# A change to a kernel

A Trainium2 kernel in raw Bass. Each change is traced through the code before it is run; then its result is given, and at the end why.

## The inputs

From the reference program:

~~~python
D_MODEL = 1024
BATCH = 1
SEQ = 512
DEPTH = 1
HEAD_DIM = 64
N_FOX_HEADS = 8
N_SB_HEADS = 8
FOX_WIDTH = N_FOX_HEADS * HEAD_DIM
SB_WIDTH = N_SB_HEADS * HEAD_DIM
MIX_WIDTH = FOX_WIDTH + SB_WIDTH
IN_COLS = 3 * FOX_WIDTH + 3 * SB_WIDTH + N_FOX_HEADS
Q_BLOCK = 128
N_MEM = 256
N_MEM_HEADS = 4
MEM_HEAD_DIM = D_MODEL // N_MEM_HEADS
D_FF = ((8 * D_MODEL // 3 + 255) // 256) * 256
CONV_WIDTH = 3
EPS = 1e-6
DEPTH_2 = 2
CHUNK = 64
N_A = DEPTH_2 // 2
N_B = DEPTH_2 - N_A
GMLP_BLOCK = 128
GATE_DIM = 2 * D_MODEL
A_GROUPS = 8
A_GROUP_DIM = GATE_DIM // A_GROUPS
B_HEADS = 8
QK_NOPE = 128
QK_ROPE = 64
V_HEAD = 128
Q_LORA = 384
KV_LORA = 256
ROPE_THETA = 10000.0
D_FF_2 = 4 * D_MODEL
_drawn_inputs = setup_inputs
def setup_inputs(seed=0):
    out = dict(first_inputs(seed))
    for name, value in second_inputs(seed + 1).items():
        if name != "x":
            out[name + "_2"] = value
    return out
def setup_inputs(seed=0):
    import zlib
    import numpy as np
    out = dict(_drawn_inputs(seed))
    spreads = {}
    factors = {'fox_out_g': 4.748,
     'sb_out_g': 4.637,
     'xattn_norm_g': 8.0,
     'mem_norm_g': 8.0,
     'ffn_norm_g': 4.35,
     'conv_b': 4.477,
     'a_ln_v_g_2': 4.817,
     'a_ln_v_b_2': 8.0,
     'b_q_norm_g_2': 8.0,
     'kv_src_norm_g_2': 4.44,
     'kv_a_norm_g_2': 3.653}
    for name, (base, spread) in spreads.items():
        noise = np.random.default_rng([zlib.crc32(name.encode()), seed]).standard_normal(out[name].shape)
        drawn = base * np.exp(spread * noise) if base else spread * noise
        out[name] = __import__('jax').numpy.asarray(drawn.astype(out[name].dtype))
    for name, factor in factors.items():
        out[name] = (out[name] * factor).astype(out[name].dtype)
    return out
~~~

## The kernel

This version passes the check below. Parts that the changes do not touch are left out, as marked.

~~~python
from contextlib import ExitStack, contextmanager
import numpy as np
import concourse.bass as bass
from concourse import mybir
F32 = mybir.dt.float32
F32R = mybir.dt.float32r
I32 = mybir.dt.int32
ALU = mybir.AluOpType
ACT = mybir.ActivationFunctionType
AX = mybir.AxisListType
P = 128
S = 512
D = 1024
KT = D // P
TT = S // P
NMEM = 256
MT = NMEM // P
# ... lines 18 to 24 left out
NOPE, ROPE, VH = 128, 64, 128
# ... lines 26 to 30 left out
COLS = 256
GRAN = 256
VECTORS = [
# ... lines 34 to 39 left out
COLUMN = {}
# ... lines 41 to 43 left out
        COLUMN[_name] = _at
        _at += _rows
NVEC = _at
# ... lines 47 to 49 left out
    def at(self, value):
        return value if self.reg is None else self.reg * self.per + value
# ... lines 52 to 61 left out
def weight_stream(w):
# ... lines 63 to 67 left out
    def rows(name, granule, stride=0):
# ... lines 69 to 89 left out
    def kv_heads(c):
        v = w["kv_w_b_2"].rearrange("(k p) n -> p k n", p=P)
        return SLOT, 8, lambda raw, i: [(raw.rearrange("p (k n) -> p k n", k=2), v[:, :, 1024 * c:1024 * c + 1024])], 0
    def mlp(up, down):
        u = lambda g, s=0: columns(up, COLS * g, stride=s)
        d = lambda g, s=0: rows(down, g, stride=s)
        return [u(0), u(1), ("loop", 7, [d(0, 4), u(2, 512), d(1, 4), u(3, 512)]), d(14), d(15)]
# ... lines 97 to 105 stand in the diff
                [columns("w_mkv", COLS * c, tiles=1) for c in range(4, 8)])
    out += [rows("w_out", c) for c in range(4)]
    out += [columns("w_mq", COLS * c) for c in range(4)] + [rows("w_mo", c) for c in range(4)]
    out += [g(0), v(0), g(1), v(1), ("loop", 4, [d(0, 4), g(2, 512), v(2, 512), d(1, 4), g(3, 512), v(3, 512)]),
            d(8), g(10), v(10), d(9), d(10)]
    out += [columns("a_w_in_2", GATE + COLS * c) for c in range(8)]
    out += [("tiles", 4)] + [columns("a_w_in_2", COLS * c) for c in range(8)]
    out += [("tiles", 2)]
    for c in range(8):
        out += [("tiles", 2)] * (c < 7) + [rows("a_w_out_2", c)]
    out += mlp("w1_0", "w2_0")
    out += [columns("b_w_q_a_2", 0), columns("b_w_q_a_2", 256, n=128, tiles=1)]
# ... lines 118 to 122 left out
def build(nc, w, out, stop=99):
    x_in, mem_in = w["x"], w["mem"]
    freq = nc.inline_tensor(np.tile((np.float32(10000.0) ** (-np.arange(0, ROPE, 2, dtype=np.float32)
                                    / np.float32(ROPE))).astype(np.float32), 4).reshape(P, 1), name="inv_freq")
    with ExitStack() as ctx:
        def sb(name, shape, dt=F32):
            return ctx.enter_context(nc.sbuf_tensor(name, shape, dt))
        def sem(name):
            return ctx.enter_context(nc.semaphore(name))
# ... lines 132 to 135 left out
        h_hi = sb("h_hi", [P, KT, S], F32R)
        h_lo = sb("h_lo", [P, KT, S], F32R)
        g_hi = sb("g_hi", [P, 4, S], F32R)
        g_lo = sb("g_lo", [P, 4, S], F32R)
        vec = sb("vec", [P, NVEC])
        ident = sb("ident", [P, P])
        ones = sb("ones", [P, P])
# ... lines 143 to 145 left out
        rstd = sb("rstd", [P, 3, S])
        rstd_col = sb("rstd_col", [P, 12])
        small = sb("small", [P, 48])
        biases = sb("biases", [P, 2, P])
        arena = sb("arena", [P, 21504])
        def at(start, *shape):
            n = int(np.prod(shape))
            v = arena[:, start:start + n]
# ... lines 154 to 164 stand in the diff
        mem_k, mem_v = at(12288, KT, NMEM), at(14336, MT, D)
        mem_q = at(0, KT, S)
# ... lines 167 to 173 stand in the diff
        bs_all, ws_t, ws_sum, ws_stage = at(16384, 8, P), at(17408, 8, P), at(18432, 8, P), at(8192, 8, P)
        lat_q, lat_kv, lat_sq = at(0, 3, S), at(1536, 2, S), at(4096, 5, S)
        mla_q, mla_k, mla_v, mla_qr = at(0, 8, S), at(4096, 8, S), at(8192, TT, 1024), at(12288, 8, S)
        rope_k, rope_t = at(18432, S), at(18944, S)
        ang, turns, pos_i = at(20480, S), at(20992, S), at(6656, S)
        rope_a, rope_b = at(20480, S), at(20992, S)
        y_final, out_stage = at(4096, KT, S), at(8192, TT, D)
# ... lines 181 to 186 stand in the diff
        tile_bank, s_bank, pt_bank, o_bank = bank[0:4], bank[4:6], bank[6], bank[7]
# ... lines 188 to 194 stand in the diff
        consts = sem("consts")
        w_loaded = [sem("w_loaded0"), sem("w_loaded1")]
        w_hi_done = sem("w_hi_done")
        w_split = sem("w_split")
        pool_gate = sem("pool_gate")
        act_gate = sem("act_gate")
        tile_full = sem("tile_full")
        tile_taken = sem("tile_taken")
        vec_t = sem("vec_t")
        hi_done = sem("hi_done")
        h_ready = sem("h_ready")
        g_ready = sem("g_ready")
        sq_done = sem("sq_done")
        acc_ready = sem("acc_ready")
        stat_full = sem("stat_full")
        std_done = sem("std_done")
        own = sem("own")
        act_own = sem("act_own")
        act_out = sem("act_out")
        t_made = sem("t_made")
        s_full = sem("s_full")
        s_masked = sem("s_masked")
        s_taken = sem("s_taken")
        p_ready = sem("p_ready")
        pt_full = sem("pt_full")
        pt_taken = sem("pt_taken")
        pv_done = sem("pv_done")
        o_taken = sem("o_taken")
        c_ready = sem("c_ready")
        gm_ready = sem("gm_ready")
        out_ready = sem("out_ready")
        stored = sem("stored")
# ... lines 227 to 230 left out
        def gain(name, i=0):
            c = COLUMN[name] + i
            return vec[:, bass.ds(c, 1)]
        UNITS = [(h, i) for h in range(8) for i in range(TT)]
        MEM_UNITS = [(h, i) for h in range(MEM_HEADS) for i in range(TT)]
        GROUP = {"fox": 2 * TT, "sb": 2 * TT, "mem": 2, "mla": TT}
        def keys(kind, i):
            return NMEM if kind == "mem" else P * (i + 1)
        stream = weight_stream(w)
        block = ctx.enter_context(nc.Block())
# ... lines 241 to 251 stand in the diff
                    sp.dma_start(dst, src).then_inc(w_loaded[slot], 16)
                chunk.n += 1
            for item in stream:
                if item[0] == "tiles":
                    continue
                if item[0] == "loop":
                    with loop(sp, item[1], [(chunk, len(item[2]))]) as i:
# ... lines 259 to 262 left out
            sp.wait_ge(out_ready, KT)
            sp.dma_start(out.rearrange("(t p) n -> p t n", p=P), out_stage).then_inc(stored, 16)
            sp.wait_ge(stored, 16)
        @block.gpsimd
        def _(pool):
            def in_turn(n, ins):
                ins.then_inc(consts, 1)
# ... lines 270 to 288 left out
            chunk, tile, loads = Count(), Count(), [Count(), Count()]
            ends = [0, 0]
            def split(item):
                size, tiles, parts, used = item
# ... lines 293 to 303 left out
                nc.gpsimd.tensor_tensor(hi, src, one, ALU.mult).then_inc(w_hi_done, 1)
                chunk.n += 1
                pool.wait_ge(w_hi_done, chunk.at(chunk.n))
# ... lines 307 to 309 left out
            for item in stream:
                if item[0] == "tiles":
                    tile.n += item[1]
                elif item[0] == "loop":
                    each, tiles, entry = len(item[2]), sum(c[1] for c in item[2]), list(ends)
# ... lines 315 to 323 left out
        def _(pe):
            chunk, tile, h_n, g_n, stats = Count(), Count(), Count(), Count(), Count()
            unit, group = Count(), Count()
            def wait_chunk():
                pe.wait_ge(w_split, chunk.at(chunk.n + 1))
# ... lines 329 to 335 left out
            def split_sum(dst, stationary, moving, arrive=None, part=None):
                n = len(stationary)
                for k in part or range(n):
                    (a_hi, a_lo), (b_hi, b_lo) = stationary[k], moving[k]
                    if arrive is not None:
                        pe.wait_ge(h_ready, arrive + k + 1)
# ... lines 342 to 370 left out
            def back(granule, tiles=range(KT), in_h=False):
                p = granule % 2
                if tiles[0] == 0:
                    wait_chunk()
                    if in_h:
                        pe.wait_ge(h_ready, h_n.n + 2)
                        h_n.n += 2
                    else:
                        pe.wait_ge(g_ready, g_n.at(g_n.n + 2))
                        g_n.n += 2
                moving = h_tiles(2, 2 * granule) if in_h else \
                    [(g_hi[:, 2 * p + k, :], g_lo[:, 2 * p + k, :]) for k in range(2)]
                for n in tiles:
                    dst = next_bank()
# ... lines 385 to 405 stand in the diff
                    full(last)
            def attention(kind, units, scores, values, n_after=lambda s: None):
                n = len(units)
                per = GROUP[kind]
                first, first_group = unit.n, group.n
                pe.wait_ge(tile_taken, tile.n)
                for s in range(n + 3):
                    if s < n:
# ... lines 414 to 417 left out
                        scores(h, i, s_bank[u % 2][:, 0:keys(kind, i)]).then_inc(s_full, 1)
# ... lines 419 to 428 left out
                    if 0 <= s - 3 < n:
# ... lines 430 to 435 left out
                        if (s - 3) % per == per - 1:
                            group.n += 1
                    n_after(s)
                unit.n += n
            def several(ops):
                for j, (dst, a, b, first, last) in enumerate(ops):
# ... lines 442 to 456 stand in the diff
                    wait_chunk()
                dst = next_bank()[:, 0:NMEM] if quarter == 0 else tile_bank[tile.n % 4][:, 0:NMEM]
                last = split_sum(dst, w_tiles(KT, slice(P * j, P * j + P)), mem_tiles(),
# ... lines 460 to 462 left out
                if s % 8 == 7:
                    chunk.n += 1
            def mem_values_of(s):
                t, half = s % 4 // 2, s % 2
# ... lines 467 to 484 left out
                                 pt[:, P * k:P * k + P], k == 0, k == i) for k in range(i + 1)])
            by_feature(arrive=h_n.n)
            h_n.n += KT
# ... lines 488 to 496 stand in the diff
            stat(sq_fox[:, 0, :])
            for c in range(3):
                by_feature()
# ... lines 500 to 529 left out
            if stop > 2:
# ... lines 531 to 536 left out
                per = [(chunk, 6), (tile, 24), (g_n, 4)]
# ... lines 538 to 540 left out
                        by_feature()
                        by_feature()
                back(8)
                by_feature()
# ... lines 545 to 555 stand in the diff
                    by_token()
                pe.wait_ge(gm_loaded, 16 * 2)
                for half in range(2):
                    b = next_bank()
                    for g in range(4):
                        last = nc.tensor.transpose(b[:, P * g:P * g + P], ws_stage[:, 4 * half + g, :], ident[:])
                    full(last)
                for half in range(2):
# ... lines 564 to 584 left out
            def mlp():
# ... lines 586 to 597 left out
            if stop > 5:
# ... lines 599 to 607 left out
                pe.wait_ge(h_ready, h_n.n + 5)
# ... lines 609 to 645 left out
            for t in range(TT):
                for half in range(2):
                    n_out = 2 * t + half
                    if t == 0:
                        pe.wait_ge(h_ready, h_n.n + 4 * half + 4)
# ... lines 651 to 660 left out
        def _(dve):
            V = nc.vector
            tile, hi_n, g_n, h_n, mine, stats, acts, made = (Count() for _ in range(8))
            sq_n, unit, group = Count(), Count(), Count()
            def keep_order(ins):
                ins.then_inc(own, 1)
                mine.n += 1
            def settle():
                dve.wait_ge(own, mine.at(mine.n))
            def take(fn):
                dve.wait_ge(tile_full, tile.at(tile.n + 1))
                b = tile_bank[tile.n % 4]
                fn(b).then_inc(tile_taken, 1)
                tile.n += 1
            def low_half(lo, hi, src, scale, ready):
                dve.wait_ge(hi_done, hi_n.at(hi_n.n + 1))
                hi_n.n += 1
                if scale is None:
                    V.tensor_tensor(lo, src, hi.bitcast(F32), ALU.subtract).then_inc(ready, 1)
# ... lines 680 to 686 stand in the diff
                g_n.n += 1
# ... lines 688 to 695 stand in the diff
                    m = n // 2
                    ins = V.tensor_tensor(s[:, 0:m, :], s[:, 0:m, :], s[:, n - m:n, :], ALU.add)
                    n -= m
                    if n > 1:
                        keep_order(ins)
                        settle()
                ins.then_inc(acc_ready, 1)
            def finish_rstd(row, col=None):
                stats.n += 1
                dve.wait_ge(std_done, stats.n)
                ins = V.reciprocal(row, row)
                if col is not None:
                    keep_order(ins)
                    ins = V.reciprocal(col, col)
                keep_order(ins)
                settle()
            def back_tile(n):
                take(lambda b: V.tensor_tensor(x[:, n, :], b[:], x[:, n, :], ALU.add))
            def back(last=None):
                for n in range(KT):
                    back_tile(n)
                    if last and n >= 1:
                        lo_h(n - 1, last)
                if last:
                    lo_h(KT - 1, last)
            def scaled(dst, by, factor=None):
                def fn(b):
                    if factor is None:
                        return V.tensor_tensor(dst, b[:], by, ALU.mult)
                    return V.scalar_tensor_tensor(dst, b[:], factor, by, ALU.mult, ALU.mult)
                return fn
            def attention(kind, units, mask, out_group, between):
                n, per = len(units), GROUP[kind]
                first = unit.n
                for s in range(n + 4):
                    if 0 <= s - 2 < n:
# ... lines 732 to 735 left out
                        if kind == "sb":
# ... lines 737 to 741 left out
                            V.tensor_tensor(prob[:, u % 2, 0:nk], prob[:, u % 2, 0:nk],
                                            stick[:, S - nk + 1:S + 1], ALU.mult).then_inc(p_ready, 1)
                        else:
                            keep_order(V.reciprocal(row_inv[:, u % 2:u % 2 + 1], row_sum[:, u % 2:u % 2 + 1]))
                            settle()
                            V.tensor_scalar(prob[:, u % 2, 0:nk], prob[:, u % 2, 0:nk],
                                            row_inv[:, u % 2:u % 2 + 1], None, ALU.mult).then_inc(p_ready, 1)
                    between(s)
                    if s < n:
# ... lines 751 to 755 left out
                        if mask is not None:
                            ins = V.tensor_tensor(b[:, nk - P:nk], b[:, nk - P:nk], mask[:], ALU.add)
# ... lines 758 to 760 left out
                        if kind != "sb":
                            ins = V.tensor_reduce(neg_max[:, u % 2:u % 2 + 1], b[:, 0:nk], AX.X, ALU.max, negate=True)
                        ins.then_inc(s_masked, 1)
                    if 0 <= s - 3 < n and (s - 3) % per == per - 1:
                        dve.wait_ge(pv_done, first + s - 3 + 1)
                        out_group((s - 3) // per, o_bank)
                        group.n += 1
                unit.n += n
            dve.wait_ge(vec_t, 1)
# ... lines 770 to 786 stand in the diff
                def two_tokens(b):
                    for t in range(MT):
                        last = V.tensor_scalar(mem_v[:, t, COLS * c:COLS * c + COLS], b[:, COLS * t:COLS * t + COLS],
                                               rstd_col[:, 4 + t:5 + t], None, ALU.mult)
                    return last
                take(two_tokens)
# ... lines 793 to 803 left out
            def head_values():
                for c in range(2):
                    for j in range(2):
                        def two_tokens(b):
                            for half in range(2):
                                t = 2 * j + half
                                last = V.tensor_scalar(fox_v[:, t, COLS * c:COLS * c + COLS],
                                                       b[:, COLS * half:COLS * half + COLS], rstd_col[:, t:t + 1],
                                                       None, ALU.mult)
                            return last
                        take(two_tokens)
            finish_rstd(rstd[:, 0, :], rstd_col[:, 0:4])
            for n in range(8):
# ... lines 817 to 829 stand in the diff
            settle()
            keep_order(V.tensor_tensor(f_a[0:8, :], f_a[0:8, :], f_z[0:8, :], ALU.subtract))
            settle()
            V.tensor_tensor_scan(neg_c[0:8, :], one_col[0:8].to_broadcast([8, S]), f_a[0:8, :], 0.0,
                                 ALU.mult, ALU.add).then_inc(c_ready, 1)
# ... lines 835 to 838 left out
            def normed(n):
                name, row, i = ("fox_out_g", 2, n) if n < 4 else ("sb_out_g", 1, n - 4)
                V.scalar_tensor_tensor(mix_o[:, n, :], mix_o[:, n, :], gain(name, i), rstd[:, row, :],
                                       ALU.mult, ALU.mult).then_inc(t_made, 1)
# ... lines 843 to 880 left out
            if stop > 1:
# ... lines 882 to 892 left out
                attention("mem", MEM_UNITS, None, mem_group,
                          lambda s: [back_tile(2 * (s - 9) % 8 + j) for j in range(2)] if 9 <= s < 20 else None)
                for n in (6, 7):
                    back_tile(n)
# ... lines 897 to 902 stand in the diff
                    for j in range(4):
                        take(lambda b: V.tensor_tensor(conv_u[:, j, 2:], b[:], rstd[:, 0, :], ALU.mult))
                def gated(granule, g_reg=0, stride=0, between=lambda: None):
                    def w_col(name, j):
                        return gain(name, g_reg * stride + 2 * granule + (j % 2) + 22 * (j // 2))
# ... lines 908 to 914 left out
                    for j in range(4):
                        dve.wait_ge(own, mine.at(mine.n - 3 + j))
                        V.scalar_tensor_tensor(conv_y[:, j, :], conv_u[:, j, 0:S], w_col("conv_w0", j),
                                               conv_y[:, j, :], ALU.mult, ALU.add).then_inc(t_made, 1)
# ... lines 919 to 921 left out
                    dve.wait_ge(t_made, made.at(made.n))
                    lows_done()
                    for j in range(2):
                        acts.n += 1
                        dve.wait_ge(act_out, acts.at(acts.n))
                        V.tensor_tensor(t_buf[:, j, :], conv_s[:, j, :], conv_y[:, 2 + j, :], ALU.mult).then_inc(t_made, 1)
                        made.n += 1
                        between()
                    dve.wait_ge(t_made, made.at(made.n))
# ... lines 931 to 939 left out
                with loop(dve, 4, [(tile, 24), (hi_n, 4), (g_n, 4), (mine, 8), (acts, 12), (made, 12)]) as i:
                    for g in range(2):
                        gated_and_back(1 + g, i, 4)
                        take_up()
# ... lines 944 to 975 stand in the diff
                V.memset(ws_t[64:128, :, 0:64], 0.0).then_inc(gm_ready, 1)
                for half in range(2):
                    take(lambda b: V.tensor_copy(ws_sum[:, 4 * half:4 * half + 4, :], b[:].rearrange("p (g n) -> p g n", n=P)))
                acts.n += 16
                dve.wait_ge(act_out, acts.n)
                for t in range(TT):
                    for c in range(4):
                        keep_order(V.bn_stats(ln_part[:, c, :], gm_v[:, t, 512 * c:512 * c + 512]))
                    settle()
                    keep_order(V.bn_aggr(ln_mv[:, t, :], ln_part[:]))
                    settle()
# ... lines 987 to 993 stand in the diff
                settle()
                for t in range(TT):
                    ins = V.tensor_scalar(gm_v[:, t, :], gm_v[:, t, :], ln_mv[:, t, 0:1], ln_std[:, t:t + 1],
# ... lines 997 to 1003 stand in the diff
                        keep_order(V.scalar_tensor_tensor(biases[:, j, :], ws_sum[:, g, :], gain("a_ln_v_b_2", c),
                                                          bs_all[:, g, :], ALU.mult, ALU.add))
                    settle()
                    for j in range(2):
                        c = 2 * g + j
                        take(lambda b: V.scalar_tensor_tensor(
                            r_buf[:, j, :].rearrange("p (t n) -> p t n", n=P), b[:].rearrange("p (t n) -> p t n", n=P),
                            gain("a_ln_v_g_2", c), biases[:, j:j + 1, :].to_broadcast([P, TT, P]), ALU.mult, ALU.add))
# ... lines 1012 to 1014 left out
                    for j in range(2):
                        dve.wait_ge(tile_taken, tile.n - 1 + j)
                        V.tensor_tensor(t_buf[:, j, :], r_buf[:, j, :], gm_u[:, 2 * g + j, :], ALU.mult).then_inc(t_made, 1)
                        made.n += 1
                    dve.wait_ge(t_made, made.n)
# ... lines 1020 to 1026 left out
            def mlp(following):
# ... lines 1028 to 1045 left out
            if stop > 5:
# ... lines 1047 to 1073 left out
                V.tensor_scalar(ang, ang, 3.1415925, -3.1415925, ALU.min, ALU.max).then_inc(t_made, 1)
# ... lines 1075 to 1097 left out
                scale = (NOPE + ROPE) ** -0.5
# ... lines 1099 to 1129 left out
            for n in range(KT):
                if stop == 99:
                    V.scalar_tensor_tensor(y_final[:, n, :], x[:, n, :], gain("final_norm_g_2", n), rstd[:, 0, :],
                                           ALU.mult, ALU.mult).then_inc(h_ready, 1)
                else:
                    V.tensor_copy(y_final[:, n, :], x[:, n, :]).then_inc(h_ready, 1)
            for t in range(TT):
                for half in range(2):
                    dve.wait_ge(tile_full, tile.n + 1)
                    b = tile_bank[tile.n % 4]
                    V.tensor_copy(out_stage[:, t, 512 * half:512 * half + 512], b[:]).then_inc(out_ready, 1)
                    tile.n += 1
        @block.scalar
        def _(act):
# ... lines 1144 to 1154 stand in the diff
            def taken(n=1):
                tile.n += n
                act.wait_ge(tile_taken, tile.at(tile.n))
            def squares(s, n, src):
                A(s[:, n, :], src, ACT.Square).then_inc(sq_done, 1)
                sq_n.n += 1
            def high_half(dst, src, scale=1.0):
# ... lines 1162 to 1168 stand in the diff
                stats.n += 1
                act.wait_ge(stat_full, stats.n)
                ins = A(row, row_src, ACT.Sqrt, scale=1.0 / width, bias=eps_t)
                if col is not None:
                    ins = A(col, col_src, ACT.Sqrt, scale=1.0 / width, bias=eps_t)
                ins.then_inc(std_done, 1)
            def back(last=False, name=None):
                if not last:
                    tile.n += KT
                    return
                for n in range(KT):
                    taken()
                    prep(n, name)
            def hi_g(granule, from_t=True):
                for j in range(2):
                    if from_t:
                        made.n += 1
                        act.wait_ge(t_made, made.at(made.n))
                    act.sem_inc(act_gate, 1)
                    high_half(g_hi[:, 2 * (granule % 2) + j, :], t_buf[:, j, :])
            def attention(kind, units, n_after=lambda s: None, n_group=lambda g: None):
                n, per = len(units), GROUP[kind]
                first = unit.n
                for s in range(n + 4):
                    if 0 <= s - 2 < n:
# ... lines 1194 to 1199 left out
                        A(prob_t[:, u % 2, 0:nk], pt_bank[:, 0:nk], ACT.Copy).then_inc(pt_taken, 1)
                    if s < n:
# ... lines 1202 to 1208 left out
                        if kind == "sb":
                            A(dst, src, ACT.Sigmoid)
                            A(keep[:, u % 2, 0:nk], src, ACT.Sigmoid, scale=-1.0).then_inc(s_taken, 1)
                        else:
                            A(dst, src, ACT.Exp, bias=neg_max[:, u % 2:u % 2 + 1],
# ... lines 1214 to 1216 left out
                    n_after(s)
                unit.n += n
            m_hi = g_hi[:].rearrange("p a b -> p (a b)").rearrange("p (k n) -> p k n", n=NMEM)
# ... lines 1220 to 1233 stand in the diff
            act.wait_ge(act_own, 1)
            A(f_a[0:8, :], f_a[0:8, :], ACT.Exp, scale=-1.0).then_inc(act_own, 1)
            act.wait_ge(act_own, 2)
            A(f_a[0:8, :], f_a[0:8, :], ACT.Ln, bias=one_col[0:8]).then_inc(act_out, 1)
            acts.n += 1
            tile.n += 4
            def squares_of_group(s, first_tile):
                def fn(g):
                    act.wait_ge(o_taken, first_tile + g + 1)
                    if first_tile:
                        act.wait_ge(h_ready, 2 * KT + g + 1)
                    squares(s, g, mix_o[:, first_tile + g, :])
                return fn
            def fox_halves(s):
                if 4 <= s < 8:
                    made.n += 1
                    act.wait_ge(t_made, made.n)
# ... lines 1251 to 1260 left out
            for n in range(4):
                made.n += 1
                act.wait_ge(t_made, made.n)
# ... lines 1264 to 1279 left out
            if stop > 2:
                root(rstd[:, 0, :], None, stat_bank[:], None, D)
                def up(granule, g_reg=0, stride=0):
                    for j in range(4):
# ... lines 1284 to 1286 left out
                        A(conv_y[:, j, :], conv_u[:, j, 2:], ACT.Identity, scale=gain("conv_w2", c),
                          bias=gain("conv_b", c)).then_inc(act_out, 1)
                        acts.n += 1
                    made.n += 4
                    for j in range(2):
                        act.wait_ge(t_made, made.at(made.n - 3 + j))
                        A(conv_s[:, j, :], conv_y[:, j, :], ACT.Silu).then_inc(act_out, 1)
# ... lines 1294 to 1297 left out
                with loop(act, 4, [(tile, 24), (hi_n, 4), (acts, 12), (made, 12)]) as i:
# ... lines 1299 to 1301 left out
                back()
                up(10)
                if stop > 3:
# ... lines 1305 to 1318 stand in the diff
                            taken()
                            act.sem_inc(act_gate, 1)
                            v = gm_v[:, 2 * j:2 * j + 2, bass.ds(i * 512 + COLS * c, COLS)]
                            A(v, v, ACT.Gelu).then_inc(act_out, 1)
                            acts.n += 1
                tile.n += 4
                for n in range(2):
                    taken()
                made.n += 1
                act.wait_ge(t_made, made.n)
                A(ln_std, ln_std, ACT.Sqrt, bias=eps_t).then_inc(act_out, 1)
                acts.n += 1
                for n in range(16):
                    if n >= 2:
                        taken()
                    A(gm_u[:, n, :], gm_u[:, n, :], ACT.Gelu).then_inc(act_out, 1)
# ... lines 1335 to 1341 left out
            def mlp(following):
                root(rstd[:, 0, :], None, stat_bank[:], None, D)
                def up(granule):
                    for j in range(2):
# ... lines 1346 to 1348 left out
                        A(g_hi[:, 2 * (granule % 2) + j, :], r_buf[:, j, :], ACT.Square).then_inc(hi_done, 1)
# ... lines 1350 to 1360 left out
            if stop > 5:
                root(rstd[:, 0, :], None, stat_bank[:], None, D)
                taken(3)
                act.dma_start(pos_i.bitcast(I32), w["positions_2"].partition_broadcast(P)).then_inc(pos_loaded, 16)
# ... lines 1365 to 1369 left out
                act.wait_ge(t_made, made.n)
                A(rope_t[:], ang, ACT.Sin).then_inc(act_out, 1)
# ... lines 1372 to 1393 left out
            if stop > 6:
                mlp(None)
            if stop != 3:
                root(rstd[:, 0, :], None, stat_bank[:], None, D)
def kernel(**inputs):
    import concourse.bacc as bacc
    from concourse.bass_utils import run_bass_kernel_spmd
    nc = bacc.Bacc("TRN2", target_bir_lowering=False, num_devices=1)
    a = {n: np.asarray(v) for n, v in inputs.items()}
# ... lines 1403 to 1421 stand in the diff
         for n, v in arrays.items()}
    out = nc.dram_tensor("out", (1, S, D), F32, kind="ExternalOutput").ap()
    build(nc, w, out[0])
    r = run_bass_kernel_spmd(nc, [arrays], core_ids=[0])
    return r.results[0]["out"]
~~~

## The check

Each version is built for the chip and then run in the instruction-level simulator with its race detector on. The run must end, and the outputs must be finite and agree with the reference within bounds. A version can fail by a data race, a semaphore race, a deadlock, NaN or inf, wrong values, a read of memory that it has not written, or a refusal by the build. The simulator fills memory that was never written with NaN and refuses most reads of bytes that still belong to an earlier tile.

## Change 1, to the kernel above

~~~diff
--- before.py
+++ after.py
@@ -97,9 +97,10 @@
     g = lambda n, s=0: columns("w_up", COLS * n, stride=s)
     v = lambda n, s=0: columns("w_up", D_FF + COLS * n, stride=s)
     d = lambda n, s=0: rows("w_down", n, stride=s)
-    out = [("tiles", 2 * KT)]
+    out = [("tiles", KT)]
     for base in (0, 3 * HEADS * HD):
         out += [columns("w_in", base + COLS * c) for c in range(4)]
+        out += [("tiles", KT)] if base == 0 else []
         out += [columns("w_in", 6 * HEADS * HD, n=HEADS, tiles=1)] if base == 0 else []
         out += [columns("w_in", base + 1024 + COLS * c) for c in range(2)]
         out += ([columns("w_mkv", COLS * c) for c in range(4)] if base == 0 else
@@ -154,11 +155,11 @@
             if len(shape) == 2:
                 return v.rearrange("p (a b) -> p a b", b=shape[1])
             return v
-        x_stage, mem_stage = at(0, TT, D), at(4096, MT, D)
+        x_stage, mem_stage = at(0, TT, D), at(14336, MT, D)
         vec_stage = at(12288, 3, P)
         mem_t = at(19456, KT, NMEM)
         sq_mem, sq_x = at(16384, KT, NMEM), at(8192, KT, S)
-        sq = at(0, KT, S)
+        sq, sq_normed = at(0, KT, S), at(4096, KT, S)
         sq_fox = at(18432, 4, S)
         fox_q, fox_k, fox_v, mix_o = at(0, 8, S), at(4096, 4, S), at(6144, TT, S), at(8192, KT, S)
         sq_sb = mix_o[:, 0:4, :]
@@ -167,7 +168,7 @@
         prob, prob_t, keep = at(16384, 2, S), at(17408, 2, S), at(18432, 2, S)
         t_buf, r_buf = at(19456, 2, S), at(20480, 2, S)
         stick = at(20480, S + 1)
-        f_z, f_a = at(20480, S), at(20992, S)
+        f_z, f_a = at(12800, S), at(13312, S)
         neg_c = rstd[:, 2, :]
         conv_u, conv_y, conv_s = at(4096, 4, S + 2), at(6656, 4, S), at(8704, 2, S)
         gm_v, gm_u = at(0, TT, GATE), at(8192, 16, S)
@@ -181,6 +182,7 @@
         neg_max, row_sum, row_inv = small[:, 0:2], small[:, 2:4], small[:, 4:6]
         eps_t, invf, phase = small[:, 6:7], small[:, 7:8], small[:, 8:9]
         one_col, b_forget = small[:, 9:10], small[:, 10:11]
+        mix0_gain = small[:, 24:32]
         ln_mv, ln_std = small[:, 12:20].rearrange("p (t s) -> p t s", s=2), small[:, 20:24]
         ln_part = biases.rearrange("p a b -> p (a b)")[:, 0:24].rearrange("p (c s) -> p c s", s=6)
         bank = [ctx.enter_context(nc.psum_tensor(f"bank{i}", [P, S], F32)) for i in range(8)]
@@ -188,7 +190,7 @@
         col_bank, stat_bank = pt_bank, o_bank
         vec_loaded = sem("vec_loaded")
         mem_loaded = sem("mem_loaded")
-        x_loaded = sem("x_loaded")
+        x_loaded = [sem(f"x_loaded{c}") for c in range(4)]
         f_loaded = sem("f_loaded")
         gm_loaded = sem("gm_loaded")
         pos_loaded = sem("pos_loaded")
@@ -241,11 +243,15 @@
         @block.sync
         def _(sp):
             chunk, loads = Count(), [Count(), Count()]
-            sp.dma_start(mem_stage, mem_in.rearrange("(t p) n -> p t n", p=P)).then_inc(mem_loaded, 16)
-            sp.dma_start(x_stage, x_in.rearrange("(t p) n -> p t n", p=P)).then_inc(x_loaded, 16)
+            x_cols = x_in.rearrange("(t p) n -> p t n", p=P)
+            for c in range(4):
+                sp.dma_start(x_stage[:, :, 256 * c:256 * c + 256], x_cols[:, :, 256 * c:256 * c + 256])\
+                  .then_inc(x_loaded[c], 16)
             def load(item, i):
                 _, _, parts, _ = item
                 slot = chunk.n % 2
+                if chunk.n == 2:
+                    sp.dma_start(mem_stage, mem_in.rearrange("(t p) n -> p t n", p=P)).then_inc(mem_loaded, 16)
                 if chunk.n >= 2:
                     sp.wait_ge(w_split, chunk.at(chunk.n - 1))
                 for dst, src in parts(raw[:, slot, :], i):
@@ -385,21 +391,23 @@
                     full(split_sum(dst[:], w_tiles(2, slice(P * n, P * n + P), rows_view), moving))
                 if tiles[-1] == KT - 1:
                     chunk.n += 1
-            def stat(acc, tokens=S, by_col=False):
+            def stat(acc, tokens=S, by_col=False, bank=stat_bank, col_at=0):
                 pe.wait_ge(acc_ready, stats.n + 1)
                 if group.n:
                     pe.wait_ge(o_taken, group.n)
                 if stats.n:
                     pe.wait_ge(std_done, stats.n)
-                last = nc.tensor.matmul(stat_bank[:, 0:tokens], ones[:], acc, start=True, stop=True)
+                if bank is not None:
+                    last = nc.tensor.matmul(bank[:, 0:tokens], ones[:], acc, start=True, stop=True)
                 for t in range(tokens // P if by_col else 0):
-                    last = nc.tensor.matmul(col_bank[:, t:t + 1], acc[:, P * t:P * t + P], ones[:, 0:1],
+                    last = nc.tensor.matmul(col_bank[:, col_at + t:col_at + t + 1], acc[:, P * t:P * t + P], ones[:, 0:1],
                                             start=True, stop=True)
                 last.then_inc(stat_full, 1)
                 stats.n += 1
             def turn(src, n_tok_tiles, tokens, loaded):
-                pe.wait_ge(loaded, 16)
                 for n in range(KT):
+                    if n % (KT // len(loaded)) == 0:
+                        pe.wait_ge(loaded[n * len(loaded) // KT], 16)
                     b = next_bank()
                     for t in range(n_tok_tiles):
                         last = nc.tensor.transpose(b[:, P * t:P * t + P], src[:, t, P * n:P * n + P], ident[:])
@@ -442,15 +450,12 @@
                     ins = nc.tensor.matmul(dst, a, b, start=first, stop=last)
                 return ins
             pe.wait_ge(consts, CONSTANTS)
-            pe.wait_ge(vec_loaded, 16 * sum(len(g) for g in VECTORS))
+            pe.wait_ge(vec_loaded, 16)
             for g, rows in enumerate(VECTORS):
                 n = sum(r for _, r in rows)
                 last = nc.tensor.transpose(s_bank[0][:, P * g:P * g + n], vec_stage[0:n, g, :], ident[0:n, 0:n])
             last.then_inc(vec_t, 1)
-            turn(mem_stage, MT, NMEM, mem_loaded)
             turn(x_stage, TT, S, x_loaded)
-            stat(sq_mem[:, 0, :], NMEM, by_col=True)
-            h_n.n += KT
             def mem_keys(s):
                 j, quarter = s % 8 // 4, s % 4
                 if s % 8 == 0:
@@ -488,9 +493,13 @@
             stat(sq_x[:, 0, :], by_col=True)
             for c in range(3):
                 by_feature()
+            turn(mem_stage, MT, NMEM, [mem_loaded])
             by_feature(1)
             by_token()
+            stat(sq_mem[:, 0, :], NMEM, by_col=True)
             by_token()
+            pe.wait_ge(h_ready, h_n.n + KT)
+            h_n.n += KT
             pe.wait_ge(c_ready, 1)
             attention("fox", UNITS, fox_scores, head_values, lambda s: mem_keys(s) if s < 32 else None)
             by_feature()
@@ -545,11 +554,11 @@
                 by_feature()
                 back(9)
                 back(10)
-                stat(sq[:, 0, :])
             if stop > 3:
                 by_token(arrive=h_n.n)
                 h_n.n += KT
                 stat(sq[:, 0, :], by_col=True)
+                stat(sq_normed[:, 0, :], by_col=True, bank=s_bank[0], col_at=TT)
                 by_token()
                 with loop(pe, 3, [(chunk, 2), (tile, 4)]):
                     by_token()
@@ -680,7 +689,8 @@
                 else:
                     V.scalar_tensor_tensor(lo, src, scale, hi.bitcast(F32), ALU.mult, ALU.subtract).then_inc(ready, 1)
             def lo_h(n, name):
-                low_half(h_lo[:, n, :], h_hi[:, n, :], x[:, n, :], gain(name, n), h_ready)
+                g = mix0_gain[:, n:n + 1] if name == "final, mix0" else gain(name, n)
+                low_half(h_lo[:, n, :], h_hi[:, n, :], x[:, n, :], g, h_ready)
             def lo_g(granule, j, src):
                 p = 2 * (granule % 2) + j
                 low_half(g_lo[:, p, :], g_hi[:, p, :], src, None, g_ready)
@@ -688,8 +698,8 @@
             def lows_done():
                 if g_n.n:
                     dve.wait_ge(g_ready, g_n.at(g_n.n))
-            def sum_squares(s, n_tiles):
-                sq_n.n += n_tiles
+            def sum_squares(s, n_tiles, made_since=None):
+                sq_n.n += n_tiles if made_since is None else made_since
                 dve.wait_ge(sq_done, sq_n.n)
                 n = n_tiles
                 while n > 1:
@@ -770,17 +780,10 @@
             keep_order(V.tensor_copy(vec[:], s_bank[0][:, 0:NVEC]))
             settle()
             for n in range(KT):
-                take(lambda b: V.tensor_copy(mem_t[:, n, :], b[:, 0:NMEM]))
-            m_hi, m_lo = (t[:].rearrange("p a b -> p (a b)").rearrange("p (k n) -> p k n", n=NMEM) for t in (g_hi, g_lo))
-            for n in range(KT):
-                low_half(m_lo[:, n, :], m_hi[:, n, :], mem_t[:, n, :], gain("mem_norm_g", n), h_ready)
-            sum_squares(sq_mem, KT)
-            for n in range(KT):
                 take(lambda b: V.tensor_copy(x[:, n, :], b[:]))
             for n in range(KT):
                 lo_h(n, "attn_norm_g")
             sum_squares(sq_x, KT)
-            finish_rstd(rstd[:, 1, 0:NMEM], rstd_col[:, 4:6])
             def mem_keys(n):
                 take(lambda b: V.tensor_tensor(mem_k[:, n, :], b[:, 0:NMEM], rstd[:, 1, 0:NMEM], ALU.mult))
             def mem_values_of(c):
@@ -817,13 +820,20 @@
                 r = slice(HD, P) if n % 2 == 0 else slice(0, HD)
                 V.memset(fox_q[r, n, :], 0.0)
             head_inputs()
+            for n in range(KT):
+                take(lambda b: V.tensor_copy(mem_t[:, n, :], b[:, 0:NMEM]))
             keep_order(V.memset(neg_c[:], 0.0))
             take(lambda b: V.tensor_tensor(f_z[0:8, :], b[0:8, :], rstd[0:8, 0, :], ALU.mult))
             dve.wait_ge(tile_taken, tile.n)
             dve.wait_ge(f_loaded, 16)
             V.tensor_scalar(f_z[0:8, :], f_z[0:8, :], b_forget[0:8], None, ALU.add).then_inc(t_made, 1)
             made.n += 1
+            m_hi, m_lo = (t[:].rearrange("p a b -> p (a b)").rearrange("p (k n) -> p k n", n=NMEM) for t in (g_hi, g_lo))
+            for n in range(KT):
+                low_half(m_lo[:, n, :], m_hi[:, n, :], mem_t[:, n, :], gain("mem_norm_g", n), h_ready)
+            sum_squares(sq_mem, KT)
             head_values()
+            finish_rstd(rstd[:, 1, 0:NMEM], rstd_col[:, 4:6])
             acts.n += 1
             dve.wait_ge(act_out, acts.n)
             keep_order(V.tensor_scalar(f_z[0:8, :], f_z[0:8, :], 0.0, None, ALU.min))
@@ -897,6 +907,8 @@
                 back("ffn_norm_g" if stop > 2 else None)
             if stop > 2:
                 V.memset(conv_u[:, :, 0:2], 0.0)
+                V.tensor_tensor(mix0_gain, vec[:, COLUMN["final_norm_g"]:COLUMN["final_norm_g"] + KT],
+                                vec[:, COLUMN["mix0"]:COLUMN["mix0"] + KT], ALU.mult)
                 sum_squares(sq, KT)
                 finish_rstd(rstd[:, 0, :])
                 def take_up():
@@ -944,32 +956,41 @@
                 gated_and_back(9)
                 take_up()
                 gated_and_back(10)
-                back()
-                sum_squares(sq, KT)
-                finish_rstd(rstd[:, 0, :])
+                back("final, mix0")
             if stop > 3:
-                for n in range(KT):
-                    V.scalar_tensor_tensor(x[:, n, :], x[:, n, :], gain("final_norm_g", n), rstd[:, 0, :],
-                                           ALU.mult, ALU.mult).then_inc(t_made, 1)
-                    made.n += 1
-                    if n:
-                        lo_h(n - 1, "mix0")
-                lo_h(KT - 1, "mix0")
-                sum_squares(sq, KT)
+                sum_squares(sq, KT, made_since=2 * KT)
+                sum_squares(sq_normed, KT, made_since=0)
                 finish_rstd(rstd[:, 0, :], rstd_col[:, 0:4])
+                dve.wait_ge(stat_full, stats.n + 1)
+                pairs = ((rstd[:, 1, :], rstd[:, 0, :], s_bank[0][:]),
+                         (rstd_col[:, 4:8], rstd_col[:, 0:4], col_bank[:, TT:2 * TT]))
+                for both, a, m in pairs:
+                    keep_order(V.tensor_tensor(both, a, m, ALU.mult))
+                settle()
+                for both, a, m in pairs:
+                    ins = V.tensor_tensor(both, both, a, ALU.mult)
+                ins.then_inc(t_made, 1)
+                made.n += 1
+                finish_rstd(rstd[:, 1, :], rstd_col[:, 4:8])
+                for both, a, m in pairs:
+                    keep_order(V.tensor_tensor(both, both, a, ALU.mult))
+                settle()
                 def gate_values(c, reg=0, stride=0):
                     for j in range(2):
                         def two_tokens(b):
                             for half in range(2):
                                 t = 2 * j + half
                                 last = V.tensor_scalar(gm_v[:, t, bass.ds(reg * stride + COLS * c, COLS)],
-                                                       b[:, COLS * half:COLS * half + COLS], rstd_col[:, t:t + 1],
+                                                       b[:, COLS * half:COLS * half + COLS], rstd_col[:, 4 + t:5 + t],
                                                        None, ALU.mult)
                             return last
                         take(two_tokens)
                 with loop(dve, 4, [(tile, 4)]) as i:
                     gate_values(0, i, 512)
                     gate_values(1, i, 512)
+                for n in range(KT):
+                    V.scalar_tensor_tensor(x[:, n, :], x[:, n, :], gain("final_norm_g", n), rstd[:, 0, :],
+                                           ALU.mult, ALU.mult)
                 for half in range(2):
                     take(lambda b: V.tensor_copy(ws_t[:, 4 * half:4 * half + 4, :], b[:].rearrange("p (g n) -> p g n", n=P)))
                 dve.wait_ge(tile_taken, tile.n)
@@ -987,7 +1008,7 @@
                 V.tensor_copy(ln_std, ln_mv[:, :, 1]).then_inc(t_made, 1)
                 made.n += 1
                 for n in range(0, 2):
-                    take(scaled(gm_u[:, n, :], rstd[:, 0, :]))
+                    take(scaled(gm_u[:, n, :], rstd[:, 1, :]))
                 acts.n += 1
                 dve.wait_ge(act_out, acts.n)
                 keep_order(V.reciprocal(ln_std, ln_std))
@@ -997,7 +1018,7 @@
                                           ALU.subtract, ALU.mult)
                 ins.then_inc(gm_ready, 1)
                 for n in range(2, 16):
-                    take(scaled(gm_u[:, n, :], rstd[:, 0, :]))
+                    take(scaled(gm_u[:, n, :], rstd[:, 1, :]))
                 def gated(g):
                     for j in range(2):
                         c = 2 * g + j
@@ -1144,11 +1165,7 @@
             A = nc.scalar.activation
             tile, hi_n, g_n, made, stats, acts, mine = (Count() for _ in range(7))
             sq_n, unit, group = Count(), Count(), Count()
-            for g, rows in enumerate(VECTORS):
-                r = 0
-                for name, n in rows:
-                    act.dma_start(vec_stage[r:r + n, g, :], w[name].rearrange("(r p) -> r p", p=P)).then_inc(vec_loaded, 16)
-                    r += n
+            act.dma_start(vec_stage, w["vectors"]).then_inc(vec_loaded, 16)
             act.dma_start(b_forget[0:8], w["b_forget"].rearrange("(p a) -> p a", a=1)).then_inc(f_loaded, 16)
             act.dma_start(invf, freq[:] if not hasattr(freq, "ap") else freq.ap()).then_inc(pos_loaded, 16)
             act.wait_ge(consts, CONSTANTS)
@@ -1162,7 +1179,10 @@
                 A(dst, src, ACT.Copy, scale=scale).then_inc(hi_done, 1)
                 hi_n.n += 1
             def prep(n, name, s=None):
-                if name:
+                if name == "final, mix0":
+                    high_half(h_hi[:, n, :], x[:, n, :], mix0_gain[:, n:n + 1])
+                    A(sq_normed[:, n, :], x[:, n, :], ACT.Square, scale=gain("final_norm_g", n)).then_inc(sq_done, 1)
+                elif name:
                     high_half(h_hi[:, n, :], x[:, n, :], gain(name, n))
                 squares(sq if s is None else s, n, x[:, n, :])
             def root(row, col, row_src, col_src, width):
@@ -1220,14 +1240,14 @@
             act.wait_ge(own, 1)
             for n in range(KT):
                 taken()
+                prep(n, "attn_norm_g", sq_x)
+            root(rstd[:, 0, :], rstd_col[:, 0:4], stat_bank[:], col_bank[:, 0:4], D)
+            tile.n += 8
+            for n in range(KT):
+                taken()
                 high_half(m_hi[:, n, :], mem_t[:, n, :], gain("mem_norm_g", n))
                 squares(sq_mem, n, mem_t[:, n, :])
-            for n in range(KT):
-                taken()
-                prep(n, "attn_norm_g", sq_x)
-            root(rstd[:, 1, 0:NMEM], rstd_col[:, 4:6], stat_bank[:, 0:NMEM], col_bank[:, 0:2], D)
-            root(rstd[:, 0, :], rstd_col[:, 0:4], stat_bank[:], col_bank[:, 0:4], D)
-            tile.n += 8 + 1
+            tile.n += 1
             made.n += 1
             act.wait_ge(t_made, made.n)
             A(f_a[0:8, :], f_z[0:8, :], ACT.Abs).then_inc(act_own, 1)
@@ -1305,14 +1325,12 @@
                     act.dma_start(ws_stage, w["a_w_s_2"].rearrange("g i j -> i g j")).then_inc(gm_loaded, 16)
                     act.dma_start(bs_all, w["a_b_s_2"].partition_broadcast(P)).then_inc(gm_loaded, 16)
                 back()
-                back(True, None)
-                root(rstd[:, 0, :], None, stat_bank[:], None, D)
+                back(True, "final, mix0")
             if stop > 3:
-                for n in range(KT):
-                    made.n += 1
-                    act.wait_ge(t_made, made.n)
-                    prep(n, "mix0")
                 root(rstd[:, 0, :], rstd_col[:, 0:4], stat_bank[:], col_bank[:, 0:4], D)
+                made.n += 1
+                act.wait_ge(t_made, made.n)
+                root(rstd[:, 1, :], rstd_col[:, 4:8], rstd[:, 1, :], rstd_col[:, 4:8], D)
                 with loop(act, 4, [(tile, 4), (acts, 4)]) as i:
                     for c in range(2):
                         for j in range(2):
@@ -1403,19 +1421,24 @@
     arrays = {}
     def give(name, v):
         arrays[name] = np.ascontiguousarray(v)
-    for name in ("x", "mem", "attn_norm_g", "w_in", "b_forget", "fox_out_g", "sb_out_g", "w_out", "xattn_norm_g",
-                 "mem_norm_g", "w_mq", "w_mkv", "w_mo", "ffn_norm_g", "w_up", "conv_b", "w_down", "positions_2",
-                 "a_w_in_2", "a_ln_v_g_2", "a_ln_v_b_2", "a_w_s_2", "a_w_out_2", "b_w_q_a_2",
-                 "b_q_norm_g_2", "b_w_q_b_2", "b_w_o_2"):
+    for name in ("x", "mem", "w_in", "b_forget", "w_out", "w_mq", "w_mkv", "w_mo", "w_up", "w_down", "positions_2",
+                 "a_w_in_2", "a_b_s_2", "a_w_s_2", "a_w_out_2", "b_w_q_a_2", "b_w_q_b_2", "b_w_o_2"):
         give(name, a[name][0])
-    for name in ("final_norm_g", "kv_src_norm_g_2", "kv_w_a_2", "kv_a_norm_g_2", "kv_w_b_2", "final_norm_g_2"):
+    for name in ("kv_w_a_2", "kv_w_b_2"):
         give(name, a[name])
-    give("a_b_s_2", a["a_b_s_2"][0])
+    rows = dict(a)
     for i in range(3):
-        give(f"conv_w{i}", a["conv_w"][0, i])
+        rows[f"conv_w{i}"] = a["conv_w"][0, i]
     for i in range(2):
-        give(f"mix{i}", a["norm_mix_g_2"][i])
-        give(f"mlp{i}", a["norm_mlp_g_2"][i])
+        rows[f"mix{i}"], rows[f"mlp{i}"] = a["norm_mix_g_2"][i], a["norm_mlp_g_2"][i]
+    vectors = np.zeros((P, len(VECTORS), P), np.float32)
+    for g, group in enumerate(VECTORS):
+        r = 0
+        for name, n in group:
+            vectors[r:r + n, g, :] = rows[name].reshape(n, P)
+            r += n
+    give("vectors", vectors)
+    for i in range(2):
         give(f"w1_{i}", a["mlp_w1_2"][i])
         give(f"w2_{i}", a["mlp_w2_2"][i])
     w = {n: nc.dram_tensor(n, v.shape, mybir.dt.from_np(v.dtype), kind="ExternalInput").ap()
~~~

### Trace

1. Hunks in order.
 - Weight stream: `("tiles", 2*KT)` becomes KT first, then KT after the four base-0 chunks.
 - Arena: `mem_stage` to 14336, new `sq_normed` at 4096, `f_z`/`f_a` to 12800/13312.
 - `mix0_gain` is `small[:, 24:32]`; `x_loaded` becomes four semaphores.
 - SP: x in four column DMAs, mem DMA issued at chunk 2.
 - PE `stat` gains `bank`, `col_at`; `turn` takes a list of semaphores.
 - PE: `vec_loaded` wait is 16; the mem turn and mem `stat` move behind x's; the final-norm `stat` becomes a pair for mix0.
 - DVE: `lo_h` and `sum_squares` variants; mem copies, lows and sum move behind `head_inputs`; mem `finish_rstd` moves behind `head_values`; final/mix0 are fused with `rstd[:, 1, :]` and `rstd_col[:, 4:8]`.
 - ACT: one vector DMA; `prep` variant; prologue reordered; two mix0 roots.
 - Host: packed `vectors` array.

2. Arena ranges. `mem_stage` is 14336..16384, `vec_stage` 12288..12672, `f_z` 12800..13312, `f_a` 13312..13824, `mem_t` 19456..21504, `sq_mem` 16384..18432. Does `f_a` collide with `mem_k` (12288..14336)? `mem_keys` on DVE follows a take of a PE tile that PE issues only after `pe.wait_ge(c_ready, 1)`, and `c_ready` is raised by the scan that reads `f_a`. That orders the reuse. `f_z` at its old 20480 would have hit the now longer-lived `mem_t`; the new place avoids it.

3. Is `sq_mem` still being read when ACT writes `prob` (also 16384)? The mem `stat` precedes the scores on PE, matmuls complete in program order as the Trainium skill states in "TensorE: Matmul & The Clock Gate", and ACT needs a score before writing. Ordered.

4. Loads. `turn(x_stage, ..., x_loaded)` has KT // 4 = 2, so n = 0, 2, 4, 6 wait on semaphores 0..3, and columns 128n..128n+127 lie in DMA c = n // 2. For mem, the list has length 1, so n = 0 waits `mem_loaded` 16. Each semaphore serves one DMA. `vec_loaded` gets 16 from one DMA and 16 is awaited; the host array has zeros in unused rows.

5. Tile counts. Base 0 has four `w_in` chunks of two tiles: 8 tiles, then mem's 8, then the forget tile. The stream gives x's KT, 8, KT; ACT gives 8 `taken`, `tile.n += 8`, 8 `taken`, `tile.n += 1`; DVE takes x 8, `head_inputs`, mem 8, then `f_z`. PE has `turn(mem_stage...)` before `by_feature(1)`. The orders agree.

6. High and low halves, squares. ACT does x's 8 `high_half` and then mem's 8; DVE does x lows and then mem lows. `sq_done` reaches 8, then 16; `sum_squares(sq_mem, KT)` waits 16. PE waits `h_ready` ≥ 16 with `h_n.n + KT` when `h_n.n` is 8. These meet.

7. Statistics, counted by hand. PE, first stat: `stat(sq_x[:, 0, :], by_col=True)` raises `stat_full` to 1. Second: `stat(sq_mem[:, 0, :], NMEM, by_col=True)` waits `acc_ready` ≥ 2 and `std_done` ≥ 1, then raises `stat_full` to 2. DVE: `finish_rstd(rstd[:, 0, :], rstd_col[:, 0:4])` waits `std_done` ≥ 1; then `finish_rstd(rstd[:, 1, 0:NMEM], rstd_col[:, 4:6])` sets `stats.n` to 2 and does `dve.wait_ge(std_done, stats.n)`, needing `std_done` ≥ 2.

8. Who raises `std_done` to 2? Only `root` on ACT does, through `ins.then_inc(std_done, 1)`. The ACT hunk removes both `root(rstd[:, 1, 0:NMEM], rstd_col[:, 4:6], ...)` and `root(rstd[:, 0, :], ...)`, and adds back only `root(rstd[:, 0, :], rstd_col[:, 0:4], ...)`. Following it: `tile.n += 8`, the mem loop with `taken`, `high_half`, `squares`, then `tile.n += 1`, the `t_made` wait, Abs, Exp, Ln, `acts.n += 1`, `tile.n += 4`. No mem root stands there. The hunk header says 14 lines to 14, which matches the printed lines, and the next hunk has the same offset of 20, so nothing was inserted between.

9. Could a left-out line (1251 to 1260) supply it? Those lines are the same before the change. A root there before the fox attention would, in the old kernel, have been ACT's third and waited for `stat_full` 3. That is the later `stat(sq_fox[:, 0, :])`, which PE issues after the attention; the passing code would itself have stuck. So the next root comes after the fox attention.

10. Can ACT get through the fox attention to that later root? DVE, held in `finish_rstd`, has not reached `V.tensor_tensor_scan(...).then_inc(c_ready, 1)`, which stands after it. PE holds at `pe.wait_ge(c_ready, 1)` before the first `scores(...)`. `s_full` and `s_masked` therefore stay at zero for the fox units, so ACT has no score to exponentiate. Circle: DVE waits for ACT's second root, ACT for scores, PE for DVE's scan. ACT's Ln does raise `act_out`, but DVE waits for that only after the blocked `finish_rstd`. No other increment breaks the circle.

11. Anything earlier? Before the stall, the fresh accesses include mem and x staging, `mem_t`, `f_z`, `f_a`. `b_forget` is guarded by `dve.wait_ge(f_loaded, 16)`. DVE's reads of `mem_t` stand behind `hi_done`, which ACT raises after waiting for `tile_taken` of the copy. `stat_bank` is rewritten only after `std_done` 1, past ACT's reading. No earlier fault shows.

12. Remaining: the mix0 pair. DVE reads `s_bank[0]` after `dve.wait_ge(stat_full, stats.n + 1)`, with `std_done` already consumed. Each product has one PSUM input and one SBUF input, legal for VectorE. `sum_squares(sq, KT, made_since=2 * KT)` matches 16 squares from eight `prep` calls. Two PE stats meet two roots and two `finish_rstd`, so this part balances, unlike the prologue. It lies behind the stall.

13. Weighing. The missing mem root is certain on every schedule: `std_done` stops at 1 while DVE needs 2 before the fox attention, and ACT cannot reach another root. No race or bad read comes before it on the printed lines. The forecast is a deadlock.

Verdict before the run: it deadlocks (chance of passing: 3 in 100).

### Result

The version deadlocked.

~~~text
DeadlockException: Deadlock detected!
simulate(): machine quiescent with 12 timeline(s) still parked — deadlock:
  Core 0: DVE waits for ACT, ACT waits for DVE.
  The program has branches, so an instruction said to be still to come may never run.
  Core 0: DVE is stuck at I-8362 (Reciprocal, kernel.py:716): std_done (Sem125) is 1 and must be >= 2. ACT I-11485 (Activation, kernel.py:1191) would add 1, but comes 129 instructions after I-11289, where ACT is stuck; 11 more instructions would add to it.
  Core 0: ACT is stuck at I-11289 (Activation, kernel.py:1233): s_masked (Sem131) is 0 and must be >= 1. DVE I-8374 (TensorReduce, kernel.py:772) would add 1, but comes 7 instructions after I-8362, where DVE is stuck; 111 more instructions would add to it.
  Core 0: SP is stuck at I-78 (DMACopy, kernel.py:258): w_split (Sem113) is 9 and must be >= 10. PL I-503 (TensorTensor, kernel.py:313) would add 1, but comes 2 instructions after I-500, where PL is stuck; 92 more instructions would add to it.
  Core 0: PE is stuck
~~~

## Trying a fix

Steps 7, 8 and 10 found this fault: DVE's `Reciprocal` needs `std_done` 2 and sees 1, ACT needs `s_masked` 1 and sees 0. The dropped mem `root` must return between the mem squares and the fox attention. The PE part of the message is cut.

~~~diff
--- before.py
+++ after.py
@@ -1248,4 +1248,5 @@
                 high_half(m_hi[:, n, :], mem_t[:, n, :], gain("mem_norm_g", n))
                 squares(sq_mem, n, mem_t[:, n, :])
+            root(rstd[:, 1, 0:NMEM], rstd_col[:, 4:6], stat_bank[:, 0:NMEM], col_bank[:, 0:2], D)
             tile.n += 1
             made.n += 1
~~~

The restored `root` waits for `stat_full` 2 and raises `std_done` to 2, while the later ACT roots shift into their right counts. PE reaches its mem `stat` using only DVE takes and the mem halves, all supplied before this wait, so no new circle appears. The root precedes ACT's Abs, but DVE awaits that result only after `finish_rstd`. The main risk is a hidden fault in the fused mix0 part or a left-out arena user. Chance of passing: 85 in 100.

The patched version passed the check.

The run confirms that the mem `root` was the one thing missing; the patched version was not run on a chip. The patch cures the fault. It gives up an overlap: Abs, Exp and Ln now wait for `stat_full` 2, where a `root` after Ln would not hold them. "using only DVE takes and the mem halves" is false: the mem `stat` waits for `acc_ready`, which also needs ACT's mem squares and DVE's sum.

## Why change 1 failed

The deciding rule comes from the code: a `wait_ge` passes only when its increments arrive, so each `finish_rstd` needs a `root` on ACT that can run before it. Before the change the prologue held both calls, one for mem and one for x, ahead of the fox attention.

A chip (not run) would hang too, since the hang guide of the Trainium skill names an unsatisfiable semaphore wait as a cause.

The trace in hindsight. The forecast was right. Steps 7, 8 and 10 decided it and hold. PE's part in step 10, the hold at `c_ready`, follows from the printed code, but the message breaks off before it could confirm it.

In step 12, "Each product has one PSUM input and one SBUF input" is too wide. It holds for the first two products only, because `V.tensor_tensor(both, both, a, ALU.mult)` takes both inputs from SBUF; nothing turns on that. Step 9 argued about left-out lines; the message settles its inference, since it puts ACT's next add to `std_done` after the point where ACT is stuck.

Step 12's reading that the mix0 pair balances is supported by the patched version, which adds only the one `root`; so is step 11's finding of no earlier fault.

To carry over. When a change moves one statistic behind another across engines, count `stat`, `root` and `finish_rstd` calls up to each wait: every `finish_rstd` needs its own `root` on ACT before ACT can block on work that follows that wait on DVE.
